# A change to a kernel

A Trainium2 kernel in Tile. Each change is traced through the code before it is run; then its result is given, and at the end why.

## The inputs

From the reference program:

~~~python
D_MODEL = 1024
BATCH = 1
SEQ = 256
DEPTH = 2
CHUNK = 64
D_MIX = D_MODEL
POOL_WINDOWS = (2, 4, 8, 16)
N_POOL_GROUPS = len(POOL_WINDOWS)
D_POOL = D_MIX // 4
POOL_GC = D_POOL // N_POOL_GROUPS
D_SGU = D_MIX // 2
SGU_HEADS = 4
SGU_HD = D_SGU // SGU_HEADS
SGU_BLOCK = 128
D_CONV = D_MIX - D_POOL - D_SGU
CONV_W = 3
D_IN = D_POOL + 2 * D_SGU + 3 * D_CONV
SPLITS = (D_POOL, D_POOL + D_SGU, D_POOL + 2 * D_SGU, D_POOL + 2 * D_SGU + D_CONV, D_POOL + 2 * D_SGU + 2 * D_CONV)
D_FF = (7 * D_MODEL) // 2
N_EXPERTS = 8
TOP_K = 2
N_DENSE = (DEPTH + 1) // 2
N_MOE = DEPTH // 2
EPS = 1e-6
kernel_name = "hybrid_pool_sgu_shortconv_moe"
_drawn_inputs = setup_inputs
def setup_inputs(seed: int = 0) -> dict:
    key = jax.random.key(seed)
    ks = jax.random.split(key, 24)
    def nrm(k, shape, scale):
        return jax.random.normal(k, shape, jnp.float32) * scale
    return {
        "x": nrm(ks[0], (BATCH, SEQ, D_MODEL), 1.0),
        "norm1_g": 1.0 + nrm(ks[1], (DEPTH, D_MODEL), 0.05),
        "w_in": nrm(ks[2], (DEPTH, D_MODEL, D_IN), D_MODEL ** -0.5),
        "pool_w": nrm(ks[3], (DEPTH, N_POOL_GROUPS, POOL_GC, POOL_GC), POOL_GC ** -0.5),
        "pool_scale": 1.0 + nrm(ks[4], (DEPTH, D_POOL), 0.1),
        "sgu_ln_g": 1.0 + nrm(ks[5], (DEPTH, D_SGU), 0.05),
        "sgu_ln_b": nrm(ks[6], (DEPTH, D_SGU), 0.02),
        "sgu_w": nrm(ks[7], (DEPTH, SGU_HEADS, SGU_BLOCK, SGU_BLOCK), SGU_BLOCK ** -0.5),
        "sgu_b": 1.0 + nrm(ks[8], (DEPTH, SGU_HEADS, SGU_BLOCK), 0.05),
        "conv_w": nrm(ks[9], (DEPTH, CONV_W, D_CONV), CONV_W ** -0.5),
        "group_g": 1.0 + nrm(ks[10], (DEPTH, D_MIX), 0.05),
        "w_out": nrm(ks[11], (DEPTH, D_MIX, D_MODEL), D_MIX ** -0.5),
        "norm2_g": 1.0 + nrm(ks[12], (DEPTH, D_MODEL), 0.05),
        "ffn_w_gate": nrm(ks[13], (N_DENSE, D_MODEL, D_FF), D_MODEL ** -0.5),
        "ffn_w_up": nrm(ks[14], (N_DENSE, D_MODEL, D_FF), D_MODEL ** -0.5),
        "ffn_w_down": nrm(ks[15], (N_DENSE, D_FF, D_MODEL), D_FF ** -0.5),
        "router_w": nrm(ks[16], (N_MOE, D_MODEL, N_EXPERTS), D_MODEL ** -0.5),
        "router_b": nrm(ks[17], (N_MOE, N_EXPERTS), 0.01),
        "moe_w_gate": nrm(ks[18], (N_MOE, N_EXPERTS, D_MODEL, D_FF), D_MODEL ** -0.5),
        "moe_w_up": nrm(ks[19], (N_MOE, N_EXPERTS, D_MODEL, D_FF), D_MODEL ** -0.5),
        "moe_w_down": nrm(ks[20], (N_MOE, N_EXPERTS, D_FF, D_MODEL), D_FF ** -0.5),
        "final_g": 1.0 + nrm(ks[21], (D_MODEL,), 0.05),
    }
def setup_inputs(seed=0):
    import zlib
    import numpy as np
    out = dict(_drawn_inputs(seed))
    spreads = {}
    factors = {'sgu_ln_b': 3.386, 'router_b': 4.577}
    for name, (base, spread) in spreads.items():
        noise = np.random.default_rng([zlib.crc32(name.encode()), seed]).standard_normal(out[name].shape)
        drawn = base * np.exp(spread * noise) if base else spread * noise
        out[name] = __import__('jax').numpy.asarray(drawn.astype(out[name].dtype))
    for name, factor in factors.items():
        out[name] = (out[name] * factor).astype(out[name].dtype)
    return out
~~~

## The kernel

This version passes the check below. Parts that the changes do not touch are left out, as marked.

~~~python
from contextlib import ExitStack
import concourse.bass as bass
import concourse.tile as tile
from concourse import mybir
from concourse._compat import with_exitstack
F32 = mybir.dt.float32
F32R = mybir.dt.float32r
BF16 = mybir.dt.bfloat16
I32 = mybir.dt.int32
AF = mybir.ActivationFunctionType
ALU = mybir.AluOpType
AX = mybir.AxisListType
PSUM = bass.MemoryType.PSUM
P = 128
D = 1024
T = 256
NB = T // P
KD = D // P
FF = 3584
NPAN = FF // 512
NE = 8
EPS = 1e-6
PAD = 16
OFF = 1000.0
NEG = -3.0e38
C_PS, C_CW, C_GA, C_GC, C_SB, C_RW = 0, 4, 16, 20, 24, 32
C_N1, C_N2 = 96, 112
C_WS = 128
N_PAR = C_WS + 2 * 4 * P
K_ID, K_IO, K_TRI, K_T8, K_SW, K_RC = 0, P, 2 * P, 3 * P, 3 * P + 64, 4 * P + 64
N_CON = K_RC
@with_exitstack
def trunk_kernel(ctx, tc, x, rows, rows_s, params, consts, pool_w, rb,
                 w_in, w_out, w_gate, w_up, w_down, m_gate, m_up, m_down, out):
    nc = tc.nc
    NRAW, NWC, NWH = 7, 5, 8
    cst = ctx.enter_context(tc.tile_pool(name="cst", bufs=1))
    wp = ctx.enter_context(tc.tile_pool(name="wp", bufs=2))
    sb = ctx.enter_context(tc.tile_pool(name="sb", bufs=2))
    mxs = ExitStack()
    mx = mxs.enter_context(tc.tile_pool(name="mx", bufs=1))
    ps = ctx.enter_context(tc.tile_pool(name="ps", bufs=4, space=PSUM))
    def bank(tag, name):
        return ps.tile([P, 512], F32, tag=tag, name=name)
    order = []
    def add_mixer(l):
        order.extend(w_in[l * 8 + i] for i in range(8))
        order.extend(w_out[l * 4 + i] for i in (1, 2, 0, 3))
# ... lines 49 to 65 left out
    def add_ffn(steps, g, u, d):
        for kind, e, n in steps:
            src = {"G": g, "U": u, "D": d}[kind]
            order.extend(src[(e * NPAN + n) * 2 + i] for i in range(2))
# ... lines 70 to 73 left out
    moe0 = 2 * len(order)
    add_ffn(moe_steps, m_gate, m_up, m_down)
    NW = len(order)
    extra = []
    HALF = (0, 2 * NW - 1)
    raws, conv, pos, slots = {}, {}, [0, 0, 0], {}
    def raw_tag(i):
        if extra:
            j = i - extra[1]
            if j < 2:
                return "xo", 2
            if (j - 2) % (NRAW + 1) == 0 and i < NW - 30:
                return "rx", 1
        return "raw", NRAW
    def w_dma(j, between=None):
        while pos[0] < min(j, NW):
            i = pos[0]
            tag, bufs = raw_tag(i)
            held = slots.setdefault(tag, [])
            if len(held) >= bufs and 2 * (held[-bufs] + 1) > pos[1]:
                return
            held.append(i)
            pool = wp if tag == "raw" else extra[0]
            t = pool.tile([P, 2048], F32, tag=tag, name=f"raw{i}", bufs=bufs)
            parts = 2 if i == 0 else 4 if i == NW - 1 else 1
            for j2 in range(parts):
                q = slice(j2 * 2048 // parts, (j2 + 1) * 2048 // parts)
                nc.sync.dma_start(t[:, q], order[i][:, q])
                if between and j2 == 0:
                    between()
            raws[i] = t
            pos[0] += 1
    def w_conv(j, eng=None):
        while pos[1] < min(j, 2 * NW):
            i = pos[1]
            w_dma(i // 2 + 1)
            r = raws[i // 2][:, (i % 2) * 1024:(i % 2 + 1) * 1024]
            h = wp.tile([P, 1024], F32R, tag="wh", name=f"wh{i}", bufs=NWH)
            lo = wp.tile([P, 1024], F32R, tag="wl", name=f"wl{i}", bufs=NWC)
            for q in [slice(0, 512), slice(512, 1024)] if i in HALF else [slice(0, 1024)]:
                nc.scalar.copy(h[:, q], r[:, q])
            e = eng or nc.vector
            cut = 704 if i >= 2 * NW - 4 else 1024
            e.tensor_tensor(lo[:, :cut], r[:, :cut], h[:, :cut].bitcast(F32), op=ALU.subtract)
            if cut < 1024:
                nc.gpsimd.tensor_tensor(lo[:, cut:], r[:, cut:], h[:, cut:].bitcast(F32), op=ALU.subtract)
            conv[i] = (h, lo)
            pos[1] += 1
            if i % 2:
                del raws[i // 2], r
    def piece(k, hold=False):
        i = pos[2]
        pos[2] += 1
        w_dma(NW)
        if hold:
            assert i < pos[1]
        else:
            w_conv(i + NWC)
        h, lo = conv.pop(i)
        return (h.rearrange("p (k n) -> p k n", k=k), lo.rearrange("p (k n) -> p k n", k=k))
    def group(k, n):
        first = pos[2]
        w_conv(first + NWC)
        return [piece(k, True) for _ in range(n)]
    def release(chain, n=NWC):
        with ExitStack() as st:
            for ins in chain:
                st.enter_context(tc.issue_after(ins.ins))
            w_conv(min(pos[2] + NWC, pos[1] + n))
    def mm3(o, xh, xl, wh, wl, start, stop):
        nc.tensor.matmul(o, xh, wh, start=start, stop=False)
        nc.tensor.matmul(o, xl, wh, start=False, stop=False)
        nc.tensor.matmul(o, xh, wl, start=False, stop=stop)
    xs = cst.tile([P, NB, D], F32, name="xs")
    con = cst.tile([P, N_CON], F32, name="con")
    par = cst.tile([P, C_WS], F32, name="par")
    rcnt = mx.tile([P, 2, T], F32, name="rcnt")
    wsT = mx.tile([P, 2, 4, P], F32, name="wsT")
    nc.sync.dma_start(xs[:, 0, :512], x[:P, :512])
    nc.scalar.dma_start(con[:, :P], consts[:, :P])
    nc.scalar.dma_start(par, params[:, :C_WS])
    w_dma(1, lambda: nc.sync.dma_start(xs[:, 0, 512:], x[:P, 512:]))
    nc.sync.dma_start(xs[:, 1], x[P:])
    w_dma(2)
    w_dma(4)
    nc.sync.dma_start(wsT, params[:, C_WS:].rearrange("p (l h i) -> p l h i", l=2, h=4))
    nc.sync.dma_start(con[:, P:], consts[:, P:K_RC])
    nc.sync.dma_start(rcnt, consts[:, K_RC:].rearrange("p (c t) -> p c t", c=2))
    def load_rows(l, eng):
        lnr = mx.tile([P, D], F32, tag="lnr", name=f"lnr{l}")
        eng.dma_start(lnr, rows[l].partition_broadcast(P))
        gbr = mx.tile([P, 512], F32, tag="gbr", name=f"gbr{l}")
        eng.dma_start(gbr, rows_s[l].partition_broadcast(P))
        return lnr, gbr
    mix_rows = [load_rows(0, nc.sync)]
    ident = con[:, K_ID:K_ID + P]
    iotam = con[:, K_IO:K_IO + P]
    swap = con[:, K_SW:K_SW + P]
    tri8 = con[:, K_T8:K_T8 + 64].rearrange("p (j i) -> p j i", j=8)
    ones = mx.tile([P, P], F32, name="ones")
    nc.vector.memset(ones, 1.0)
    mhalf = cst.tile([P, 2], F32, name="mhalf")
    nc.vector.memset(mhalf, -0.5)
    nc.scalar.copy(mhalf[:, 1:2], mhalf[:, 0:1])
    ones_b = cst.tile([P, P], BF16, name="ones_b")
    nc.vector.memset(ones_b, 1.0)
    tri_b = cst.tile([P, P], BF16, name="tri_b")
    rwg = cst.tile([P, KD, NE], F32, name="rwg")
    def load_rest():
        nc.vector.tensor_copy(tri_b, con[:, K_TRI:K_TRI + P])
        nc.gpsimd.memset(wsT[64:, :, :, :64], 0.0)
        nc.vector.tensor_tensor(scg, par[:, C_PS:C_PS + 4], par[:, C_GA:C_GA + 4], op=ALU.mult)
        nc.vector.tensor_tensor(rwg, par[:, C_RW:C_RW + 64].rearrange("p (k e) -> p k e", k=KD),
                                par[:, C_N2 + 8:C_N2 + 16].unsqueeze(2).to_broadcast([P, KD, NE]), op=ALU.mult)
    pwbd = mx.tile([P, 2, 2, P], F32, name="pwbd")
    nc.gpsimd.memset(pwbd, 0.0)
# ... lines 190 to 193 left out
    rb_t = cst.tile([P, NE], F32, name="rb_t")
    nc.gpsimd.dma_start(rb_t, rb.partition_broadcast(P))
    scg = cst.tile([P, 4], F32, name="scg")
    apad = mx.tile([P, 2, PAD + T], F32, name="apad")
    nc.gpsimd.memset(apad[:, :, :PAD], 0.0)
    s_t = mx.tile([P, 2, PAD + T], F32, name="s_t")
    nc.gpsimd.memset(s_t[:, :, :PAD], 0.0)
    t_t = mx.tile([P, 2, PAD + T], F32, name="t_t")
    nc.gpsimd.memset(t_t[:, :, :PAD], 0.0)
    def col(name):
        return sb.tile([P, 1], F32, tag="col", name=name, bufs=24)
    def t2(name, dt=F32):
        return sb.tile([P, 512], dt, tag="t2", name=name, bufs=10)
    def rstd_of(ms, name, ins=False):
        r = col(name)
        i = nc.gpsimd.tensor_tensor(r, ms, mhalf[:, :1], op=ALU.pow)
        return (r, i) if ins else r
    last_junk = []
    def stats(b, nm, ins=False):
        junk = t2(f"junk{nm}{b}", BF16)
        last_junk[:] = [junk]
        ss = [col(f"ss{nm}{b}{i}") for i in range(2)]
        for i in range(2):
            q = slice(i * 512, (i + 1) * 512)
            nc.scalar.activation(junk, xs[:, b, q], AF.Square, scale=1.0 / 32.0, accum_out=ss[i])
        tot = col(f"tot{nm}{b}")
        nc.vector.scalar_tensor_tensor(tot, ss[0], EPS, ss[1], op0=ALU.add, op1=ALU.add)
        if ins:
            return (tot, *rstd_of(tot, f"rs{nm}{b}", True))
        return tot, rstd_of(tot, f"rs{nm}{b}")
    def transpose4(src, i, nm, tag="mm"):
        pt = bank(tag, f"tr{nm}")
        for c in range(4):
            nc.tensor.transpose(pt[:, c * P:(c + 1) * P], src[:, (i * 4 + c) * P:(i * 4 + c + 1) * P], ident)
        return pt
    def split(hi, lo, pt):
        return (nc.scalar.copy(hi, pt),
                nc.vector.tensor_tensor(lo, pt, hi.bitcast(F32), op=ALU.subtract))
    def big(name, dt=F32R):
        return sb.tile([P, KD, T], dt, tag="big", name=name, bufs=4)
    def scaled_T(b, nm, c0, hT, lT):
        pts = [transpose4(xs[:, b], i, f"{nm}{b}{i}").rearrange("p (c t) -> p c t", c=4) for i in range(2)]
        xg = []
        for i in range(2):
            g = par[:, c0 + i * 4:c0 + i * 4 + 4].unsqueeze(2).to_broadcast([P, 4, P])
            t = t2(f"xg{nm}{b}{i}").rearrange("p (c t) -> p c t", c=4)
            nc.vector.tensor_tensor(t, pts[i], g, op=ALU.mult)
            xg.append(t)
        for i in range(2):
            q = (slice(None), slice(i * 4, i * 4 + 4), slice(b * P, (b + 1) * P))
            ch = split(hT[q], lT[q], xg[i])
        return ch
    def token_products(acc, hT, lT, groups, between=None):
        k0 = 0
        for gi, n in enumerate(groups):
# ... lines 249 to 258 left out
    def channel_products(acc, hT, lT):
        for c in range(2):
            wh, wl = piece(8)
            o = acc[:, c * T:(c + 1) * T]
            for k in range(KD):
                nc.tensor.matmul(o, wh[:, k], hT[:, k], start=k == 0, stop=False)
                nc.tensor.matmul(o, wh[:, k], lT[:, k], start=False, stop=False)
                nc.tensor.matmul(o, wl[:, k], hT[:, k], start=False, stop=k == KD - 1)
        return acc
    def rms_row(rss, nm, tag):
        rr = mx.tile([P, 2, T], F32, tag="rr", name=f"rr{nm}")
        prr = bank(tag, f"prr{nm}")
        for b in range(NB):
            dg = t2(f"dg{nm}{b}")[:, :P]
            nc.vector.tensor_scalar(dg, ident, rss[b], None, op0=ALU.mult)
            nc.tensor.matmul(prr[:, b * P:(b + 1) * P], ones, dg, start=True, stop=True)
        nc.scalar.copy(rr[:, 0], prr[:, :T])
        nc.scalar.activation(rr[:, 1], prr[:, :T], AF.Square)
        return rr
    def mixer(l, hT, lT, tots, rss, after):
        def token_panel(nm, tag):
            acc = [bank(tag, f"{nm}{l}{b}") for b in range(NB)]
            token_products(acc, hT, lT, (3, 1) if nm == "v" else (1, 1, 1, 1))
            return acc
        def channel_panel(nm, tag="mm"):
            return channel_products(bank(tag, f"{nm}{l}"), hT, lT).rearrange("p (c t) -> p c t", c=2)
# ... lines 285 to 291 left out
        for b in range(NB):
            st = sb.tile([P, 8], F32, tag="st", name=f"st{l}{b}")
            nc.vector.bn_stats(st[:, :6], pv[b])
            mv = sb.tile([P, 2], F32, tag="mv", name=f"mv{l}{b}")
# ... lines 296 to 307 left out
        us = []
# ... lines 309 to 337 left out
        def sh(t, n):
            return slice(PAD - n, PAD + T - n)
# ... lines 340 to 348 left out
        def group_rstd(sq, nm):
            res = []
            pss = bank("mm", f"ssq{nm}{l}")
            for b in range(NB):
                for c in range(2):
                    nc.tensor.matmul(pss[:, b * P:(b + 1) * P], sq[:, c, b * P:(b + 1) * P], ones,
                                     start=c == 0, stop=c == 1)
            for b in range(NB):
                ms = col(f"ms{nm}{l}{b}")
                nc.vector.tensor_scalar(ms, pss[:, b * P:b * P + 1], 1.0 / 256.0, EPS, op0=ALU.mult, op1=ALU.add)
                res.append(rstd_of(ms, f"r{nm}{l}{b}"))
            return res
# ... lines 361 to 369 left out
        py = bank("dn", f"py{l}").rearrange("p (c t) -> p c t", c=2)
# ... lines 371 to 383 left out
            def cw(j):
                i = C_CW + l * 6 + j * 2 + c
                return par[:, i:i + 1]
# ... lines 387 to 400 left out
        def project(acc, b, k, w, first, last):
            wh, wl = w
            tk = slice(b * P, (b + 1) * P)
            for n in range(2):
                q = slice(n * 512, (n + 1) * 512)
                mm3(acc[b][n], yT[:, k, tk], yTl[:, k, tk], wh[:, 0, q], wl[:, 0, q], first, last)
        def project_out(acc, b, r):
            for n in range(2):
                q = slice(n * 512, (n + 1) * 512)
                nc.vector.scalar_tensor_tensor(xs[:, b, q], acc[b][n], r[b], xs[:, b, q], op0=ALU.mult, op1=ALU.add)
        def accs(tag, nm):
            return [[bank(tag, f"o{nm}{l}{b}{n}") for n in range(2)] for b in range(NB)]
# ... lines 413 to 425 left out
        if l == 1:
            mxs.close()
            extra[:] = [ctx.enter_context(tc.tile_pool(name="wx", bufs=1)), pos[0]]
# ... lines 429 to 444 left out
    def dense_ffn(hT, lT, rss, after):
        gact, hTs, acc = {}, {}, {}
        rB = None
        def v(t):
            return t.rearrange("p (c t) -> p c t", c=2)
        for kind, e, n in dense_steps:
# ... lines 451 to 485 left out
            else:
# ... lines 487 to 491 left out
                for g in (1, 3) if last else (1, 1, 1, 1):
                    ws = group(1, g) if g > 1 else [piece(1)]
                    for b in range(NB):
# ... lines 495 to 502 left out
                        if last and k0 > 0:
                            with tc.high_priority():
                                for i in range(2):
                                    q = slice(i * 512, (i + 1) * 512)
# ... lines 507 to 509 left out
    posm = cst.tile([P, NB, NE, 2], F32, name="posm")
    combx = cst.tile([P, NB, NE, 2], F32R, name="combx")
    light = cst.tile([P, NE], F32, name="light")
    heavy = cst.tile([P, NE], F32, name="heavy")
    nlight = cst.tile([P, NE], F32, name="nlight")
    cnti = cst.tile([P, NE], I32, name="cnti")
    cmax = cst.tile([P, 1], I32, name="cmax")
    lg = cst.tile([P, NB, NE], F32, name="lg")
    rank = cst.tile([P, NB, NE], F32, name="rank")
    selb = cst.tile([P, NB, NE], BF16, name="selb")
    rsx = cst.tile([P, NB, 2], F32R, name="rsx")
    last_pow = []
    def route_block(b, xh, xl):
        pts = [transpose4(xs[:, b], i, f"r{b}{i}") for i in range(2)]
        xT = []
        for i in range(2):
            t = t2(f"rT{b}{i}")
            if i == 0:
                nc.scalar.copy(t, pts[i])
            else:
                nc.vector.tensor_copy(t, pts[i])
            xT.append(t.rearrange("p (c t) -> p c t", c=4))
        _, rs, pw = stats(b, "r", True)
        plt = bank("mm", f"plt{b}")
        for k in range(KD):
            nc.tensor.matmul(plt[:NE, :P], rwg[:, k], xT[k // 4][:, k % 4], start=k == 0, stop=k == KD - 1)
        lt = sb.tile([NE, P], F32, tag="lt", name=f"lt{b}")
        nc.vector.tensor_copy(lt, plt[:NE, :P])
        plb = bank("mm", f"plb{b}")
        nc.tensor.transpose(plb[:, :NE], lt, ident[:NE, :NE])
        nc.vector.scalar_tensor_tensor(lg[:, b], plb[:, :NE], rs, rb_t, op0=ALU.mult, op1=ALU.add)
        li = lg[:, b].unsqueeze(1).to_broadcast([P, NE, NE])
        lj = lg[:, b].unsqueeze(2).to_broadcast([P, NE, NE])
        gt = sb.tile([P, NE, NE], F32, tag="r64", name=f"r_gt{b}", bufs=2)
        eq = sb.tile([P, NE, NE], F32, tag="r64", name=f"r_eq{b}", bufs=2)
# ... lines 545 to 557 left out
    def keep_warm(n):
        pw = bank("dn", "warm")
        for _ in range(n):
            nc.tensor.matmul(pw, ones_b, last_junk[0], start=True, stop=True)
    def route_slots():
        pr = bank("mm", "prank")
# ... lines 564 to 574 left out
    def route_rest(pr):
        def s8(name):
            return cst.tile([P, NB, NE], F32, name=name)
        def s1(name):
            return cst.tile([P, NB, 1], F32, name=name)
        tmp, hot = s8("r_tmp"), [s8("r_o0"), s8("r_o1")]
        mx = [s1("r_m0"), s1("r_m1")]
        for r in range(2):
            nc.vector.tensor_scalar(hot[r], rank, float(r), None, op0=ALU.is_equal)
            nc.vector.tensor_tensor(tmp, hot[r], lg, op=ALU.mult)
            nc.vector.tensor_reduce(mx[r], tmp, axis=AX.X, op=ALU.add)
        ex, den, p1, p2 = s1("r_ex"), s1("r_den"), s1("r_p1"), s1("r_p2")
        nc.vector.tensor_tensor(ex, mx[1], mx[0], op=ALU.subtract)
        nc.scalar.activation(ex, ex, AF.Exp)
        nc.vector.tensor_scalar(den, ex, 1.0, None, op0=ALU.add)
        nc.vector.reciprocal(p1, den)
        nc.vector.tensor_tensor(p2, ex, p1, op=ALU.mult)
        comb = s8("r_comb")
        nc.vector.tensor_tensor(comb, hot[0], p1.to_broadcast([P, NB, NE]), op=ALU.mult)
        nc.vector.tensor_tensor(tmp, hot[1], p2.to_broadcast([P, NB, NE]), op=ALU.mult)
        nc.vector.tensor_tensor(comb, comb, tmp, op=ALU.add)
        nc.vector.tensor_copy(combx[:, :, :, 0], comb)
        nc.vector.tensor_tensor(combx[:, :, :, 1], comb, combx[:, :, :, 0].bitcast(F32), op=ALU.subtract)
        cm = cst.tile([P, 1], F32, name="r_cm")
        nc.vector.tensor_reduce(cm, pr[:, 16:24], axis=AX.X, op=ALU.max)
        nc.vector.tensor_copy(cmax, cm)
    def one_hot(p, nm):
        S = sb.tile([P, NB, 2, P], F32R, tag="S", name=f"S{nm}{p}", bufs=1)
        io = iotam.rearrange("p (h t) -> p h t", h=2).unsqueeze(1).to_broadcast([P, 2, 2, 64])
        for b in range(NB):
            nc.vector.tensor_tensor(S[:, b].rearrange("p j (h t) -> p j h t", h=2), io,
                                    posm[:, b, 2 * p:2 * p + 2].unsqueeze(3).to_broadcast([P, 2, 2, 64]),
                                    op=ALU.is_equal)
        return S
    def one_hot_T(S, e, nm):
        return slot_rest(slot_products(S, e, nm), e, nm)
    def slot_products(S, e, nm):
        j = e % 2
        pst = bank("mm", f"pst{nm}")
        for b in range(NB):
            nc.tensor.transpose(pst[:, b * P:(b + 1) * P], S[:, b, j].bitcast(F32), ident)
        for b in range(NB):
            nc.tensor.matmul(pst[:, T:T + 2], S[:, b, j], rsx[:, b], start=b == 0, stop=b == 1)
        for b in range(NB):
            nc.tensor.matmul(pst[:, T + 2:T + 4], S[:, b, j], combx[:, b, e], start=b == 0, stop=b == 1)
        return pst
    def slot_rest(pst, e, nm):
        ST = sb.tile([P, NB, P], F32R, tag="ST", name=f"ST{nm}", bufs=4)
        nc.scalar.copy(ST, pst[:, :T].rearrange("p (b t) -> p b t", b=NB))
        pv = pst[:, T:T + 4].rearrange("p (s h) -> p s h", h=2)
        rh = sb.tile([P, 2], F32, tag="rh", name=f"rh{nm}", bufs=2)
        rs = sb.tile([P, 2], F32, tag="rsl", name=f"rsl{nm}", bufs=4)
        nc.vector.tensor_copy(rh, pv[:, :, 0])
        nc.vector.tensor_tensor(rs, rh, pv[:, :, 1], op=ALU.add)
        et = sb.tile([P, P], F32, tag="et", name=f"et{nm}", bufs=1)
        nc.vector.scalar_tensor_tensor(et, swap, light[:, e:e + 1], ident, op0=ALU.mult, op1=ALU.add)
        E = sb.tile([P, P], F32, tag="E", name=f"E{nm}", bufs=4)
        nc.vector.tensor_scalar(E, et, rs[:, :1], None, op0=ALU.mult)
        return ST, rs, E
    def gather(S, xh, xl, i, X, nm, tag="mm"):
        px = gather_products(S, xh, xl, i, nm, tag)
        gather_high(px, i, X)
        gather_low(px, i, X)
    def gather_products(S, xh, xl, i, nm, tag):
        px = bank(tag, f"px{nm}{i}").rearrange("p (c j t) -> p c j t", c=2, j=2)
        for c in range(2):
            q = slice((i * 2 + c) * P, (i * 2 + c + 1) * P)
            for b in range(NB):
                r = S[:, b].rearrange("p j t -> p (j t)")
                o = px[:, c].rearrange("p j t -> p (j t)")
                nc.tensor.matmul(o, xh[:, b, q], r, start=b == 0, stop=False)
                nc.tensor.matmul(o, xl[:, b, q], r, start=False, stop=b == 1)
        return px
    def gather_high(px, i, X):
        for c in range(2):
            g = par[:, C_N2 + 8 + i * 2 + c:C_N2 + 9 + i * 2 + c]
            nc.scalar.activation(X[0][:, i * 2 + c], px[:, c], AF.Copy, scale=g)
    def gather_low(px, i, X):
        for c in range(2):
            g = par[:, C_N2 + 8 + i * 2 + c:C_N2 + 9 + i * 2 + c]
            nc.vector.scalar_tensor_tensor(X[1][:, i * 2 + c], px[:, c], g,
                                           X[0][:, i * 2 + c].bitcast(F32), op0=ALU.mult, op1=ALU.subtract)
    def fold_high(X, e):
        q = (slice(None), slice(None), e % 2, slice(64, P))
        nc.scalar.activation(X[0][q], X[0][q].bitcast(F32), AF.Copy, scale=heavy[:, e:e + 1])
    def fold_low(X, e):
        q = (slice(None), slice(None), e % 2, slice(64, P))
        nc.vector.scalar_tensor_tensor(X[0][q], X[1][q].bitcast(F32), light[:, e:e + 1], X[0][q].bitcast(F32),
                                       op0=ALU.mult, op1=ALU.add)
    def x_tiles(p, nm):
        if p % 2 and nm == "e":
            return [extra[0].tile([P, KD, 2, P], F32R, tag="xo", name=f"x{nm}{p}{i}", bufs=2) for i in range(2)]
        return [sb.tile([P, KD, 2, P], F32R, tag="big", name=f"x{nm}{p}{i}", bufs=4) for i in range(2)]
    def y_split(acc, rs, i, nm):
        yh, yl = t2(f"yh{nm}{i}", F32R), t2(f"yl{nm}{i}", F32R)
        nc.scalar.activation(yh, acc, AF.Copy, scale=rs[:, 1:2])
        nc.vector.scalar_tensor_tensor(yl, acc, rs[:, 1:2], yh.bitcast(F32), op0=ALU.mult, op1=ALU.subtract)
        return yh, yl
    def scatter(ys, i, nm):
        q = slice(i * 512, (i + 1) * 512)
        for b in range(NB):
            po = bank("mm", f"po{nm}{b}{i}")
            for m, (ST, y) in enumerate(ys):
                nc.tensor.matmul(po, ST[:, b], y[0], start=m == 0, stop=False)
                nc.tensor.matmul(po, ST[:, b], y[1], start=False, stop=m == len(ys) - 1)
            nc.vector.tensor_tensor(xs[:, b, q], po, xs[:, b, q], op=ALU.add)
    fin_row = []
    def moe(xh, xl, pr):
        gs, us, hTs, acc = {}, {}, {}, {}
        X, ST, rs, E, Sp, cnt = {}, {}, {}, {}, {}, {}
        mm = nc.tensor.matmul
        before, behind, now = {}, {}, [-1]
        def on(n, *todo):
            before.setdefault(n, []).extend(todo)
        def pe_on(n, *todo):
            behind.setdefault(n, []).extend(todo)
        def next_piece(k):
            now[0] += 1
            for f in before.pop(now[0], []):
                f()
            return piece(k)
        def piece_done():
            for f in behind.pop(now[0], []):
                f()
        def turn(e, n, s, pe, late):
            b = {}
            def turned():
                g, u = gs.pop((e, n)), us.pop((e, n))
                b["g"], b["u"] = bank("mm", f"gt{e}{n}"), bank("mm", f"ut{e}{n}")
                for src, o in ((g, b["g"]), (u, b["u"])):
                    for c in range(4):
                        q = slice(c * P, (c + 1) * P)
                        mm(o[:, q], src[:, q], E[e], start=True, stop=True)
            def silu():
                b["sg"] = t2(f"esg{e}{n}")
                nc.scalar.activation(b["sg"], b.pop("g"), AF.Silu)
            def times():
                b["h"] = t2(f"eh{e}{n}")
                nc.vector.tensor_tensor(b["h"], b.pop("u"), b.pop("sg"), op=ALU.mult)
            def high():
                b["hh"] = t2(f"ehh{e}{n}", F32R)
                nc.scalar.copy(b["hh"], b["h"])
            def low():
                b["hl"] = t2(f"ehl{e}{n}", F32R)
                nc.vector.tensor_tensor(b["hl"], b["h"], b["hh"].bitcast(F32), op=ALU.subtract)
            def fold_h():
                hh, hl, h = (b.pop(k).rearrange("p (c t) -> p c t", c=4) for k in ("hh", "hl", "h"))
                nc.vector.scalar_tensor_tensor(hh[:, :, 64:], hh[:, :, 64:].bitcast(F32), nlight[:, e:e + 1],
                                               h[:, :, 64:], op0=ALU.mult, op1=ALU.add)
                hTs[e, n] = (hh, hl)
            pe_on(s + pe, turned)
            for d, f in zip(late, (silu, times, high, low, fold_h)):
                on(s + d, f)
        def begin(p):
            Sp[p] = one_hot(p, "e")
            X[p] = x_tiles(p, "e")
        def third(e, todo):
            with tc.If(cnt[e] > 64):
                for o, a, w in todo:
                    mm(o, a, w, start=False, stop=False)
        def splits(m, i, s):
            y = {}
            def high():
                y["h"] = t2(f"yhe{m}{i}", F32R)
                nc.scalar.activation(y["h"], acc[m][i], AF.Copy, scale=rs[m][:, 1:2])
            def low():
                y["l"] = t2(f"yle{m}{i}", F32R)
                nc.vector.scalar_tensor_tensor(y["l"], acc[m][i], rs[m][:, 1:2], y["h"].bitcast(F32),
                                               op0=ALU.mult, op1=ALU.subtract)
            on(s, high)
            on(s + 1, low)
            return y
# ... lines 747 to 750 left out
                def products(b=b, o=o):
                    o["p"] = bank("mm", f"po{nm}{b}{i}")
                    for k, (m, y) in enumerate(ys):
                        mm(o["p"], ST[m][:, b], y["h"], start=k == 0, stop=False)
                        mm(o["p"], ST[m][:, b], y["l"], start=False, stop=k == len(ys) - 1)
                def add(b=b, o=o):
                    nc.vector.tensor_tensor(xs[:, b, q], o.pop("p"), xs[:, b, q], op=ALU.add)
                pe_on(s + b, products)
                on(s + b + 2, add)
        def chunk(p, i, s):
            o = {}
            def products():
                o["p"] = gather_products(Sp[p], xh, xl, i, f"e{p}", "mm")
            pe_on(s, products)
            on(s + 1, lambda: gather_high(o["p"], i, X[p]))
            on(s + 2, lambda: gather_low(o.pop("p"), i, X[p]))
        def slots(p, s):
            for j in range(2):
                e, o = 2 * p + j, {}
                def products(e=e, o=o):
                    o["p"] = slot_products(Sp[p], e, f"e{e}")
                def rest(e=e, o=o):
                    ST[e], rs[e], E[e] = slot_rest(o.pop("p"), e, f"e{e}")
                pe_on(s + 2 * j, products)
                on(s + 2 * j + 1, rest)
        with tc.high_priority():
            begin(0)
            for i in range(4):
                gather(Sp[0], xh, xl, i, X[0], "e0", "dn")
            nc.vector.tensor_scalar(heavy, light, -1.0, 1.0, op0=ALU.mult, op1=ALU.add)
            nc.vector.tensor_copy(cnti, pr[:, 16:24])
            for e in range(2):
                fold_high(X[0], e)
                fold_low(X[0], e)
        nc.vector.tensor_scalar(nlight, light, -1.0, None, op0=ALU.mult)
        for e in range(NE):
            cnt[e] = nc.values_load(cnti[0:1, e:e + 1], engines=[mybir.EngineType.PE], min_val=0, max_val=T)
        flat = [(e, n) for kind, e, n in moe_steps if kind == "G"]
        G0, U0, D0 = 0, 4, 8
        def gate_up(kind, e, n):
            p, j = e // 2, e % 2
            pp = bank("mm", f"{kind}e{e}{n}")
            todo = []
            for kh in range(4):
                wh, wl = next_piece(2)
                for k in range(2):
                    mm(pp, X[p][0][:, kh * 2 + k, j], wh[:, k], start=kh + k == 0, stop=False)
                    todo.append((pp, X[p][1][:, kh * 2 + k, j], wh[:, k]))
                for k in range(1 if kh == 3 else 2):
                    mm(pp, X[p][0][:, kh * 2 + k, j], wl[:, k], start=False, stop=False)
                if kh < 3:
                    piece_done()
            third(e, todo)
            mm(pp, X[p][0][:, KD - 1, j], wl[:, 1], start=False, stop=True)
            piece_done()
            t = t2(f"e{kind}{e}{n}")
            nc.scalar.copy(t, pp)
            (gs if kind == "G" else us)[e, n] = t
        def down(e, n):
            if n == 0:
                acc[e] = [bank("dn", f"edn{e}{i}") for i in range(2)]
            hh, hl = hTs.pop((e, n))
            todo = []
            for kk in range(4):
                wh, wl = next_piece(1)
                for i in range(2):
                    q = slice(i * 512, (i + 1) * 512)
                    mm(acc[e][i], hh[:, kk], wh[:, 0, q], start=n == 0 and kk == 0, stop=False)
                    todo.append((acc[e][i], hl[:, kk], wh[:, 0, q]))
                if kk < 3:
                    for i in range(2):
                        mm(acc[e][i], hh[:, kk], wl[:, 0, i * 512:(i + 1) * 512], start=False, stop=False)
                    piece_done()
            third(e, todo)
            for i in range(2):
                mm(acc[e][i], hh[:, 3], wl[:, 0, i * 512:(i + 1) * 512], start=False, stop=n == NPAN - 1)
            piece_done()
        def down_last(e, n):
            hh, hl = hTs.pop((e, n))
            for i in range(2):
                todo = []
                for j2 in range(2):
# ... lines 833 to 837 left out
                    for k in range(2 - j2):
                        mm(acc[e][i], hh[:, j2 * 2 + k], wl[:, k], start=False, stop=False)
                    if j2 == 0:
                        piece_done()
                third(e, todo)
                mm(acc[e][i], hh[:, 3], wl[:, 1], start=False, stop=True)
                piece_done()
                y = y_split(acc[e][i], rs[e], i, f"e{e}")
                scatter([(ST[e], y)], i, "l")
        EN = mybir.EngineType
        with tc.manual_schedule(engines={EN.PE, EN.Activation, EN.DVE, EN.SP}):
            for it, (e, n) in enumerate(flat):
                p, j = e // 2, e % 2
                s = now[0] + 1
                last = it == len(flat) - 1
                if it > 0:
                    turn(*flat[it - 1], s, G0, (G0 + 1, G0 + 2, G0 + 3, U0, U0 + 1))
                if it == 0:
                    on(s + G0 + 2, lambda: route_rest(pr))
                    slots(0, s + U0)
                if j == 1 and p + 1 < NE // 2:
                    if n == 1:
                        on(s + D0, lambda p=p: begin(p + 1))
                    elif 2 <= n < 6:
                        chunk(p + 1, n - 2, s + D0 + 1)
                    elif n == 6:
                        for m in range(2):
                            on(s + G0 + 2 + 2 * m, lambda e=e, p=p, m=m: fold_high(X[p + 1], e + 1 + m))
                            on(s + G0 + 3 + 2 * m, lambda e=e, p=p, m=m: fold_low(X[p + 1], e + 1 + m))
                        slots(p + 1, s + D0)
                if j == 1 and n == 0 and p > 0:
                    for i in range(2):
                        ys = [(m, splits(m, i, s + (U0 + 1 if i else G0 + 1))) for m in (e - 3, e - 2)]
                        scatters(ys, i, s + (D0 if i else U0), f"e{e}")
                if e == NE - 1 and n == 5:
                    fin = extra[0].tile([P, D], F32, tag="rx", name="fin", bufs=1)
                    nc.scalar.dma_start(fin, rows[2].partition_broadcast(P))
                    fin_row[:] = [fin[:, :512], fin[:, 512:]]
                gate_up("G", e, n)
                gate_up("U", e, n)
                if last:
                    turn(e, n, s, D0, (D0 + 1, D0 + 1, D0 + 2, D0 + 3, D0 + 3))
                if it > 0:
                    down(*flat[it - 1])
            for i in range(2):
                scatters([(e - 1, splits(e - 1, i, now[0] + 1 + i))], i, now[0] + 2 + i, f"e{e - 1}")
            down_last(e, n)
            for k in sorted(set(before) | set(behind)):
                for f in behind.pop(k, []) + before.pop(k, []):
                    f()
    def finish(nm):
# ... lines 889 to 899 left out
        rs = []
# ... lines 901 to 910 left out
    def overflow(xh, xl):
        cm = nc.values_load(cmax[0:1, 0:1], min_val=0, max_val=T)
        with tc.If(cm > P):
            nc.vector.tensor_scalar(posm, posm, -float(P), None, op0=ALU.add)
            for e in range(NE):
                if e % 2 == 0:
                    S = one_hot(e // 2, "v")
                    X = x_tiles(e // 2, "v")
                    for i in range(4):
                        gather(S, xh, xl, i, X, f"v{e}")
                ST, rs, _ = one_hot_T(S, e, f"v{e}")
                acc = [bank("dn", f"vdn{e}{i}") for i in range(2)]
                def conv3(src, k):
                    r = wp.tile([P, 2048], F32, tag="raw", name="vraw", bufs=NRAW)
                    nc.sync.dma_start(r, src)
                    res = []
                    for i in range(2):
                        h = wp.tile([P, 1024], F32R, tag="wh", name="vwh", bufs=NWH)
                        lo = wp.tile([P, 1024], F32R, tag="wl", name="vwl", bufs=NWC)
                        split(h, lo, r[:, i * 1024:(i + 1) * 1024])
                        res.append((h.rearrange("p (k n) -> p k n", k=k), lo.rearrange("p (k n) -> p k n", k=k)))
                    return res
# ... lines 933 to 960 left out
    def entry(nm, c0):
        hT, lT = big(f"hT{nm}"), big(f"lT{nm}")
        st = {}
        def after(b):
            with tc.high_priority():
                ch = scaled_T(b, nm, c0, hT, lT)
            st[b] = stats(b, nm)
            return ch
        return hT, lT, st, after
    def of(st, i):
        return [st[b][i] for b in range(NB)]
    hT, lT, st, after = entry("a", C_N1)
# ... lines 973 to 979 left out
    hT, lT, st, _ = nxt
    nxt = entry("c", C_N1 + 8)
    dense_ffn(hT, lT, of(st, 1), nxt[3])
    hT, lT, st, _ = nxt
    xh = sb.tile([P, NB, D], F32R, tag="big", name="xh", bufs=4)
    xl = sb.tile([P, NB, D], F32R, tag="big", name="xl", bufs=4)
    def after_r(b):
        with tc.high_priority():
            return route_block(b, xh, xl)
# ... lines 989 to 991 left out
        pr = route_slots()
# ... lines 993 to 997 left out
def kernel(**inputs):
# ... lines 999 to 1003 left out
    def up_blocks(w):
        n, _, c = w.shape
        a = w.reshape(n, 2, 4, P, c // 512, 512).transpose(0, 4, 1, 3, 2, 5)
        return cc(a).reshape(-1, P, 2048)
    def down_blocks(w):
        n, r, _ = w.shape
        a = w.reshape(n, r // 256, 2, P, 1024).transpose(0, 1, 3, 2, 4)
        return cc(a).reshape(-1, P, 2048)
    def col_blocks(w):
        return cc(w.reshape(KD, P, 2, P).transpose(1, 2, 0, 3)).reshape(1, P, 2048)
# ... lines 1014 to 1029 left out
    for c0, nm in ((C_N1, "norm1_g"), (C_N2, "norm2_g")):
        par[:, c0:c0 + 16] = f[nm].reshape(2, KD, P).transpose(2, 0, 1).reshape(P, 16)
    par[:, C_RW:C_RW + 64] = f["router_w"][0].reshape(KD, P, NE).transpose(1, 0, 2).reshape(P, 64)
    par[:, C_WS:] = f["sgu_w"].transpose(3, 0, 1, 2).reshape(P, -1)
    con = np.zeros((P, N_CON + 2 * T), np.float32)
    con[:, K_ID:K_ID + P] = np.eye(P)
    con[:, K_IO:K_IO + P] = np.arange(P) - OFF
    con[:, K_T8:K_T8 + 64] = np.tril(np.ones((8, 8)), -1).reshape(1, 64)
    con[:, K_TRI:K_TRI + P] = np.triu(np.ones((P, P)), 1)
    con[:, K_SW:K_SW + P] = np.roll(np.eye(P), 64, axis=1)
    for c in range(2):
        for h in range(2):
            win = 2 ** (1 + c * 2 + h)
            con[h * 64:(h + 1) * 64, K_RC + c * T:K_RC + (c + 1) * T] = 1.0 / np.minimum(np.arange(T) + 1, win)
    ff_gate, ff_up = (np.concatenate([col_blocks(f[n][0, :, c:c + 256]) for c in range(0, FF, 256)])
                      for n in ("ffn_w_gate", "ffn_w_up"))
    ff_gate[:2] = up_blocks(f["ffn_w_gate"][:, :, :512])
# ... lines 1047 to 1068 left out
    args = [nc.dram_tensor(k, v.shape, mybir.dt.from_np(v.dtype), kind="ExternalInput").ap()
            for k, v in arrays.items()]
    args.append(nc.dram_tensor("out_0_dram", (T, D), F32, kind="ExternalOutput").ap())
# ... lines 1072 to 1076 left out
~~~

## The check

Each version is built for the chip and then run in the instruction-level simulator with its race detector on. The run must end, and the outputs must be finite and agree with the reference within bounds. A version can fail by a data race, a semaphore race, a deadlock, NaN or inf, wrong values, a read of memory that it has not written, or a refusal by the build. The simulator fills memory that was never written with NaN and refuses most reads of bytes that still belong to an earlier tile. Tile gives a tile its slot at its first write; tiles of one tag take their slots in the order in which the code first writes them, while other ready work may be reordered; a deadlock over slots is found when the kernel is built. The race detector takes semaphore waits and drains, with what follows from them, as order. Queue order serves between TensorE's matmuls and transposes, except in the row-tile case below; on another engine it does not order a compute instruction's write after an earlier compute instruction's read, whatever the distance. It also counts as data races, when nothing orders them, two engines on one PSUM bank and 32-partition quadrant, reads included; two matmuls from different row tiles of one tiling mode into one bank and quadrant; and two Pool instructions in which different Q7 cores both read or both write the same 16 partitions, the cores being counted from each operand's start partition. A wait on an engine's compute instruction covers its earlier compute instructions. Most reads of SBUF or PSUM bytes last written under another tensor's name are refused, padding included.

## Change 1, to the kernel above

~~~diff
--- before.py
+++ after.py
@@ -27,13 +27,13 @@
 C_N1, C_N2 = 96, 112
 C_WS = 128
 N_PAR = C_WS + 2 * 4 * P
-K_ID, K_IO, K_TRI, K_T8, K_SW, K_RC = 0, P, 2 * P, 3 * P, 3 * P + 64, 4 * P + 64
+K_ID, K_IO, K_T8, K_TRI, K_RC = 0, P, 2 * P, 2 * P + 64, 3 * P + 64
 N_CON = K_RC
 @with_exitstack
 def trunk_kernel(ctx, tc, x, rows, rows_s, params, consts, pool_w, rb,
                  w_in, w_out, w_gate, w_up, w_down, m_gate, m_up, m_down, out):
     nc = tc.nc
-    NRAW, NWC, NWH = 7, 5, 8
+    NRAW, NWC, NWH = 7, 6, 8
     cst = ctx.enter_context(tc.tile_pool(name="cst", bufs=1))
     wp = ctx.enter_context(tc.tile_pool(name="wp", bufs=2))
     sb = ctx.enter_context(tc.tile_pool(name="sb", bufs=2))
@@ -128,7 +128,7 @@
         if hold:
             assert i < pos[1]
         else:
-            w_conv(i + NWC)
+            w_conv(min(i + NWC, i - (i - moe0) % 4 + NWH) if i >= moe0 else i + NWC)
         h, lo = conv.pop(i)
         return (h.rearrange("p (k n) -> p k n", k=k), lo.rearrange("p (k n) -> p k n", k=k))
     def group(k, n):
@@ -145,7 +145,8 @@
         nc.tensor.matmul(o, xl, wh, start=False, stop=False)
         nc.tensor.matmul(o, xh, wl, start=False, stop=stop)
     xs = cst.tile([P, NB, D], F32, name="xs")
-    con = cst.tile([P, N_CON], F32, name="con")
+    con = cst.tile([P, K_TRI], F32, name="con")
+    tri = mx.tile([P, P], F32, name="tri")
     par = cst.tile([P, C_WS], F32, name="par")
     rcnt = mx.tile([P, 2, T], F32, name="rcnt")
     wsT = mx.tile([P, 2, 4, P], F32, name="wsT")
@@ -157,7 +158,8 @@
     w_dma(2)
     w_dma(4)
     nc.sync.dma_start(wsT, params[:, C_WS:].rearrange("p (l h i) -> p l h i", l=2, h=4))
-    nc.sync.dma_start(con[:, P:], consts[:, P:K_RC])
+    nc.sync.dma_start(con[:, P:], consts[:, P:K_TRI])
+    nc.sync.dma_start(tri, consts[:, K_TRI:K_RC])
     nc.sync.dma_start(rcnt, consts[:, K_RC:].rearrange("p (c t) -> p c t", c=2))
     def load_rows(l, eng):
         lnr = mx.tile([P, D], F32, tag="lnr", name=f"lnr{l}")
@@ -168,7 +170,6 @@
     mix_rows = [load_rows(0, nc.sync)]
     ident = con[:, K_ID:K_ID + P]
     iotam = con[:, K_IO:K_IO + P]
-    swap = con[:, K_SW:K_SW + P]
     tri8 = con[:, K_T8:K_T8 + 64].rearrange("p (j i) -> p j i", j=8)
     ones = mx.tile([P, P], F32, name="ones")
     nc.vector.memset(ones, 1.0)
@@ -180,7 +181,7 @@
     tri_b = cst.tile([P, P], BF16, name="tri_b")
     rwg = cst.tile([P, KD, NE], F32, name="rwg")
     def load_rest():
-        nc.vector.tensor_copy(tri_b, con[:, K_TRI:K_TRI + P])
+        nc.vector.tensor_copy(tri_b, tri)
         nc.gpsimd.memset(wsT[64:, :, :, :64], 0.0)
         nc.vector.tensor_tensor(scg, par[:, C_PS:C_PS + 4], par[:, C_GA:C_GA + 4], op=ALU.mult)
         nc.vector.tensor_tensor(rwg, par[:, C_RW:C_RW + 64].rearrange("p (k e) -> p k e", k=KD),
@@ -203,7 +204,7 @@
     def col(name):
         return sb.tile([P, 1], F32, tag="col", name=name, bufs=24)
     def t2(name, dt=F32):
-        return sb.tile([P, 512], dt, tag="t2", name=name, bufs=10)
+        return sb.tile([P, 512], dt, tag="t2", name=name, bufs=8)
     def rstd_of(ms, name, ins=False):
         r = col(name)
         i = nc.gpsimd.tensor_tensor(r, ms, mhalf[:, :1], op=ALU.pow)
@@ -511,7 +512,8 @@
     combx = cst.tile([P, NB, NE, 2], F32R, name="combx")
     light = cst.tile([P, NE], F32, name="light")
     heavy = cst.tile([P, NE], F32, name="heavy")
-    nlight = cst.tile([P, NE], F32, name="nlight")
+    pad_op = cst.tile([P, 1], F32, name="pad_op")
+    sg_t, h_t = (cst.tile([P, 512], F32, name=nm) for nm in ("sg_t", "h_t"))
     cnti = cst.tile([P, NE], I32, name="cnti")
     cmax = cst.tile([P, 1], I32, name="cmax")
     lg = cst.tile([P, NB, NE], F32, name="lg")
@@ -533,7 +535,7 @@
         plt = bank("mm", f"plt{b}")
         for k in range(KD):
             nc.tensor.matmul(plt[:NE, :P], rwg[:, k], xT[k // 4][:, k % 4], start=k == 0, stop=k == KD - 1)
-        lt = sb.tile([NE, P], F32, tag="lt", name=f"lt{b}")
+        lt = sb.tile([NE, P], F32, tag="lt", name=f"lt{b}", bufs=1)
         nc.vector.tensor_copy(lt, plt[:NE, :P])
         plb = bank("mm", f"plb{b}")
         nc.tensor.transpose(plb[:, :NE], lt, ident[:NE, :NE])
@@ -626,11 +628,7 @@
         rs = sb.tile([P, 2], F32, tag="rsl", name=f"rsl{nm}", bufs=4)
         nc.vector.tensor_copy(rh, pv[:, :, 0])
         nc.vector.tensor_tensor(rs, rh, pv[:, :, 1], op=ALU.add)
-        et = sb.tile([P, P], F32, tag="et", name=f"et{nm}", bufs=1)
-        nc.vector.scalar_tensor_tensor(et, swap, light[:, e:e + 1], ident, op0=ALU.mult, op1=ALU.add)
-        E = sb.tile([P, P], F32, tag="E", name=f"E{nm}", bufs=4)
-        nc.vector.tensor_scalar(E, et, rs[:, :1], None, op0=ALU.mult)
-        return ST, rs, E
+        return ST, rs
     def gather(S, xh, xl, i, X, nm, tag="mm"):
         px = gather_products(S, xh, xl, i, nm, tag)
         gather_high(px, i, X)
@@ -681,7 +679,8 @@
     fin_row = []
     def moe(xh, xl, pr):
         gs, us, hTs, acc = {}, {}, {}, {}
-        X, ST, rs, E, Sp, cnt = {}, {}, {}, {}, {}, {}
+        X, ST, rs, Sp, cnt, many = {}, {}, {}, {}, {}, {}
+        EN = mybir.EngineType
         mm = nc.tensor.matmul
         before, behind, now = {}, {}, [-1]
         def on(n, *todo):
@@ -698,32 +697,48 @@
                 f()
         def turn(e, n, s, pe, late):
             b = {}
+            def cols(t):
+                return t.rearrange("p (c t) -> p c t", c=4)
             def turned():
                 g, u = gs.pop((e, n)), us.pop((e, n))
                 b["g"], b["u"] = bank("mm", f"gt{e}{n}"), bank("mm", f"ut{e}{n}")
                 for src, o in ((g, b["g"]), (u, b["u"])):
                     for c in range(4):
                         q = slice(c * P, (c + 1) * P)
-                        mm(o[:, q], src[:, q], E[e], start=True, stop=True)
+                        nc.tensor.transpose(o[:, q], src[:, q], ident)
+            def halves(o, src):
+                nc.vector.tensor_reduce(cols(o)[:, :, :64], src.rearrange("p (c h t) -> p c t h", c=4, h=2),
+                                        op=ALU.add, axis=AX.X)
+            def sum_g():
+                b["h"], g = sg_t, b.pop("g")
+                with tc.If(many[e] > 64) as c:
+                    nc.vector.tensor_copy(b["h"], g)
+                with c.Else():
+                    halves(b["h"], g)
             def silu():
-                b["sg"] = t2(f"esg{e}{n}")
-                nc.scalar.activation(b["sg"], b.pop("g"), AF.Silu)
+                nc.scalar.activation(b["h"], b["h"], AF.Silu)
             def times():
-                b["h"] = t2(f"eh{e}{n}")
-                nc.vector.tensor_tensor(b["h"], b.pop("u"), b.pop("sg"), op=ALU.mult)
+                u, h, us = b.pop("u"), b["h"], h_t
+                with tc.If(many[e] > 64) as c:
+                    nc.vector.tensor_tensor(us, u, h, op=ALU.mult)
+                    nc.vector.tensor_copy(pad_op, pad_op)
+                with c.Else():
+                    halves(us, u)
+                    nc.vector.tensor_tensor(cols(us)[:, :, :64], cols(us)[:, :, :64], cols(h)[:, :, :64], op=ALU.mult)
+                b["h"] = us
             def high():
                 b["hh"] = t2(f"ehh{e}{n}", F32R)
                 nc.scalar.copy(b["hh"], b["h"])
             def low():
-                b["hl"] = t2(f"ehl{e}{n}", F32R)
-                nc.vector.tensor_tensor(b["hl"], b["h"], b["hh"].bitcast(F32), op=ALU.subtract)
-            def fold_h():
-                hh, hl, h = (b.pop(k).rearrange("p (c t) -> p c t", c=4) for k in ("hh", "hl", "h"))
-                nc.vector.scalar_tensor_tensor(hh[:, :, 64:], hh[:, :, 64:].bitcast(F32), nlight[:, e:e + 1],
-                                               h[:, :, 64:], op0=ALU.mult, op1=ALU.add)
+                hh, h = cols(b.pop("hh")), cols(b.pop("h"))
+                hl = cols(t2(f"ehl{e}{n}", F32R))
+                with tc.If(many[e] > 64) as c:
+                    nc.vector.tensor_tensor(hl, h, hh.bitcast(F32), op=ALU.subtract)
+                with c.Else():
+                    nc.vector.tensor_tensor(hh[:, :, 64:], h[:, :, :64], hh[:, :, :64].bitcast(F32), op=ALU.subtract)
                 hTs[e, n] = (hh, hl)
             pe_on(s + pe, turned)
-            for d, f in zip(late, (silu, times, high, low, fold_h)):
+            for d, f in zip(late, (sum_g, silu, times, high, low)):
                 on(s + d, f)
         def begin(p):
             Sp[p] = one_hot(p, "e")
@@ -770,7 +785,7 @@
                 def products(e=e, o=o):
                     o["p"] = slot_products(Sp[p], e, f"e{e}")
                 def rest(e=e, o=o):
-                    ST[e], rs[e], E[e] = slot_rest(o.pop("p"), e, f"e{e}")
+                    ST[e], rs[e] = slot_rest(o.pop("p"), e, f"e{e}")
                 pe_on(s + 2 * j, products)
                 on(s + 2 * j + 1, rest)
         with tc.high_priority():
@@ -782,9 +797,11 @@
             for e in range(2):
                 fold_high(X[0], e)
                 fold_low(X[0], e)
-        nc.vector.tensor_scalar(nlight, light, -1.0, None, op0=ALU.mult)
+        for t in (pad_op, sg_t, h_t):
+            nc.vector.memset(t, 0.0)
         for e in range(NE):
-            cnt[e] = nc.values_load(cnti[0:1, e:e + 1], engines=[mybir.EngineType.PE], min_val=0, max_val=T)
+            cnt[e], many[e] = (nc.values_load(cnti[0:1, e:e + 1], engines=[t], min_val=0, max_val=T)
+                               for t in (EN.PE, EN.DVE))
         flat = [(e, n) for kind, e, n in moe_steps if kind == "G"]
         G0, U0, D0 = 0, 4, 8
         def gate_up(kind, e, n):
@@ -796,15 +813,15 @@
                 for k in range(2):
                     mm(pp, X[p][0][:, kh * 2 + k, j], wh[:, k], start=kh + k == 0, stop=False)
                     todo.append((pp, X[p][1][:, kh * 2 + k, j], wh[:, k]))
-                for k in range(1 if kh == 3 else 2):
-                    mm(pp, X[p][0][:, kh * 2 + k, j], wl[:, k], start=False, stop=False)
+                    if kh * 2 + k < KD - 1:
+                        mm(pp, X[p][0][:, kh * 2 + k, j], wl[:, k], start=False, stop=False)
                 if kh < 3:
                     piece_done()
             third(e, todo)
             mm(pp, X[p][0][:, KD - 1, j], wl[:, 1], start=False, stop=True)
             piece_done()
             t = t2(f"e{kind}{e}{n}")
-            nc.scalar.copy(t, pp)
+            nc.scalar.activation(t, pp, AF.Copy, scale=rs[e][:, :1])
             (gs if kind == "G" else us)[e, n] = t
         def down(e, n):
             if n == 0:
@@ -844,7 +861,6 @@
                 piece_done()
                 y = y_split(acc[e][i], rs[e], i, f"e{e}")
                 scatter([(ST[e], y)], i, "l")
-        EN = mybir.EngineType
         with tc.manual_schedule(engines={EN.PE, EN.Activation, EN.DVE, EN.SP}):
             for it, (e, n) in enumerate(flat):
                 p, j = e // 2, e % 2
@@ -853,8 +869,8 @@
                 if it > 0:
                     turn(*flat[it - 1], s, G0, (G0 + 1, G0 + 2, G0 + 3, U0, U0 + 1))
                 if it == 0:
-                    on(s + G0 + 2, lambda: route_rest(pr))
-                    slots(0, s + U0)
+                    on(s + G0, lambda: route_rest(pr))
+                    slots(0, s + G0)
                 if j == 1 and p + 1 < NE // 2:
                     if n == 1:
                         on(s + D0, lambda p=p: begin(p + 1))
@@ -876,7 +892,7 @@
                 gate_up("G", e, n)
                 gate_up("U", e, n)
                 if last:
-                    turn(e, n, s, D0, (D0 + 1, D0 + 1, D0 + 2, D0 + 3, D0 + 3))
+                    turn(e, n, s, D0, (D0 + 1, D0 + 1, D0 + 2, D0 + 2, D0 + 3))
                 if it > 0:
                     down(*flat[it - 1])
             for i in range(2):
@@ -918,7 +934,7 @@
                     X = x_tiles(e // 2, "v")
                     for i in range(4):
                         gather(S, xh, xl, i, X, f"v{e}")
-                ST, rs, _ = one_hot_T(S, e, f"v{e}")
+                ST, rs = one_hot_T(S, e, f"v{e}")
                 acc = [bank("dn", f"vdn{e}{i}") for i in range(2)]
                 def conv3(src, k):
                     r = wp.tile([P, 2048], F32, tag="raw", name="vraw", bufs=NRAW)
@@ -1036,7 +1052,6 @@
     con[:, K_IO:K_IO + P] = np.arange(P) - OFF
     con[:, K_T8:K_T8 + 64] = np.tril(np.ones((8, 8)), -1).reshape(1, 64)
     con[:, K_TRI:K_TRI + P] = np.triu(np.ones((P, P)), 1)
-    con[:, K_SW:K_SW + P] = np.roll(np.eye(P), 64, axis=1)
     for c in range(2):
         for h in range(2):
             win = 2 ** (1 + c * 2 + h)
~~~

### Trace

1. Hunks in order.
- Constants: `K_T8`=256, `K_TRI`=320, `K_RC`=448, `K_SW` gone. `NWC` goes 5 to 6 (tag `wl`).
- `piece` caps lookahead from `moe0` on.
- `con` becomes [P,320]; new `tri` [P,128] in `mx`, own DMA, read by `load_rest`.
- Tag `t2` 10 to 8, `lt` 2 to 1, `et` and `E` removed.
- `nlight` removed; `pad_op`, `sg_t`, `h_t` added in `cst`.
- `turn`: plain transposes, then DVE `If`/`Else` blocks on `many[e]`.
- New DVE `values_load`; matmuls in `gate_up` interleaved; gate/up copy scaled by `rs[e][:, :1]`.
- `route_rest` and `slots(0)` move to pieces 0-3; last `turn` offsets change; host `K_SW` write removed.

2. Constants. `con[:, P:]` has 192 columns and `consts[:, P:K_TRI]` has 128..319, also 192. `tri` takes 320..447, and `rcnt` takes from 448, 512 columns; the host array is 448+512 wide. `tri8` reads 256..319, inside `con`. `load_rest`'s call site is left out; Tile orders its copy after the DMA if it follows in code. As `wsT`, also in `mx`, is touched there too, it runs while `mx` is open. Closed for the printed lines.

3. Space per partition, change only.
- `cst`: con −1024, nlight −32, pad_op +32 (padded), sg_t and h_t +4096: +3072.
- `sb`: t2 −4096, E −2048, et −512, lt −512: −7168.
- `wp`: +4096.
- Sum: 0. After `mx` closes the peak is therefore unchanged.
- Absolute: wp 57344+32768+24576=114688; visible cst 16032; visible sb 57408; wx 3·8192=24576. Total 212704 against about 208 KiB.
- With `mx` open there is +512 for `tri`: visible mx is 23936, below wx's 24576. `mx` tiles in left-out lines could hold up to about 750 more bytes within the limit, so this total cannot be completed.

4. Weight slots: does lookahead 6 overrun `wh` (8) or `wl` (6)? At piece i=g0 of a MoE group, conversion runs to g0+6; at g0+1, g0+7; at g0+2 and g0+3, `min` gives g0+8. The eight `wh` are g0..g0+7, while `third` still needs g0..g0+3, so none needs a slot of its own group. For `wl`, index i+5 reuses the slot of i−1, whose matmuls precede in code, including the last one after `third`. At the border, conversion runs to at most moe0+6, within the cap. `group` with n=3 converts first..first+5: six `wl`, eight `wh` suffice. No cycle.

5. Raw tiles. `held[-7]` is i//2−7 when raw i//2 is wanted; 2(i//2−6) is not above i, so the early return does not fire and `raws[i // 2]` exists.

6. Algebra of `turn`. Before, the output was src[j]·rs[j] + light·src[j±64]·rs[j±64]. Now ACT scales rows by `rs[e][:, :1]` (partition = slot, as `pp` has slots on partitions), the transpose gives [column, slot], and `halves` views "p (c h t) -> p c t h" as [P,4,64,2], reduced over h to [P,4,64]. That is the same sum in the first 64 slots. For a heavy expert the copy is unsummed, matching light=0. Transposes take F32 SBUF and write F32 PSUM, four disjoint quarters of one bank; nothing accumulates, so the flags cleared by each do not matter.

7. Does the light case read unwritten bytes? `silu` and `high` cover all 512 columns while `Else` writes only the first 64 of each 128. `nc.vector.memset(t, 0.0)` for `sg_t` and `h_t` comes before the loop under the same names. Afterwards the rest holds zeros or finite values of an earlier expert; repeated silu stays finite. `low` then overwrites `hh[:, :, 64:]` with h−hh, the former result with nlight=−1. `high` on ACT and `low` on DVE touch one tile, which Tile orders.

8. `hl` is written only when `many[e] > 64`. Its readers are the entries of `todo` in `third`, under `cnt[e] > 64`. Both registers load `cnti[0:1, e:e + 1]`, which is written once by DVE. Thus hl is never read unwritten. `hl` is neither read by the `wl` matmuls nor elsewhere printed.

9. Conditional blocks. Each contains DVE work only; `c.Else()` directly follows. Instruction counts are 1/1, 2/2 (with `pad_op`) and 1/1, so either branch advances DVE equally. Is each operand legal? `tensor_tensor(us, u, h)` has one PSUM input; the second `Else` op has both inputs in SBUF, starting at partition 0; outputs are fp32, or F32R for `hh` and `hl`. `us` is local to `times`, whereas `turned` pops the outer `us`. `EN` is set at the top of `moe`, before its first use.

10. WAR on the single `sg_t` and `h_t`. Within an iteration: sum_g (piece 1), silu (2), times (3), high (4), low (5). The next sum_g comes a full iteration later; ACT's reads are cross-engine reads which Tile guards with semaphores. No cycle arises, since ACT's `high` precedes the next `times` in code, and `manual_schedule` keeps the code's order in ACT's queue and in DVE's.

11. `t2` with 8 slots, busiest iteration (j=1, n=0, p>0). Piece 1: two yh; 2: two yl; end of G: g; piece 4: hh; before 5: hl, then yh ×2 for i=1. That makes 4+1+1+1+2=9 live, one above 8. Is it a deadlock? The ninth write, on ACT, needs the first y set freed by the scatter products behind pieces 4 and 5. PE needs for these: pieces 4-5, already converted; the y tiles, written; and `mm` banks. Of the banks, G's is freed by the earlier ACT copy and gt/ut by DVE at pieces 1 and 3, leaving U, po0, po1 in four. PE therefore advances without the blocked ACT write. Then g, hh, hl, four y and u fill exactly 8; u needs no further slot, and the next g follows the down matmuls. This resolves as a stall.

12. Other `t2` moments. Ordinary iteration: g, hh, hl, u plus the earlier pair, at most 6. Tail: hh, hl, y0h, y0l, y1h and the `y_split` pair make 7. The mixer and `dense_ffn` use `t2` in left-out lines; their live count cannot be formed.

13. Iteration 0. `before[0]` runs `route_rest`, which writes `combx`; `behind[0]` runs products for e=0; `before[1]` sets `rs[0]`, and `rs[1]` comes at 3. `gate_up` first uses `rs[0]` after piece 3, so the name exists. Banks: pr, G, pst0, pst1, four at most, with pr freed in route_rest. Later pairs set `rs` at pieces 9 and 11 of n=6, before the next expert. `rsl` has 4 slots: rs0/rs1 are last used at e=3, n=0, and rs4 is written at e=3, n=6.

14. Interleave in `gate_up`: start on kh+k==0 only, `kh * 2 + k < KD - 1` leaves out k=7, and that product closes with stop. Each product appears once.

15. Last turn: transposes behind 8, sum_g and silu at 9, times and high at 10, low at 11. List order keeps dependence order, and `hTs[7,6]` exists before `down_last`. `overflow` unpacks two values, matching `return ST, rs`; it already discarded E.

16. Weighing. No printed line gives a certain fault. The riskiest new access is ACT's full-width read of `sg_t`/`h_t` in the light case, closed by the memset loop. Residual risk, first met at build: `t2` at 8 in unseen mixer and dense lines, and 512 more bytes in `mx`. The forecast is a pass.

Verdict before the run: it passes the check (chance of passing: 72 in 100).

### Result

The version passed the check. It also gave the right result on a Trainium2 chip.

## Why change 1 passed

A near version read memory that it had not written, or went out of bounds:

~~~text
RuntimeError: Attempt to read data for sbuf tensor esg00_4490 (id: 636) accessed memory that's potentially conflicting with
  - sqc1_3768 (line 205, id: 540)
~~~

From that version to this one (the hunks that bear on the fault; 6 others are left out):

~~~diff
--- before.py
+++ after.py
@@ -512,4 +514,5 @@
     heavy = cst.tile([P, NE], F32, name="heavy")
     pad_op = cst.tile([P, 1], F32, name="pad_op")
+    sg_t, h_t = (cst.tile([P, 512], F32, name=nm) for nm in ("sg_t", "h_t"))
     cnti = cst.tile([P, NE], I32, name="cnti")
     cmax = cst.tile([P, 1], I32, name="cmax")
@@ -708,5 +711,5 @@
                                         op=ALU.add, axis=AX.X)
             def sum_g():
-                b["h"], g = t2(f"esg{e}{n}"), b.pop("g")
+                b["h"], g = sg_t, b.pop("g")
                 with tc.If(many[e] > 64) as c:
                     nc.vector.tensor_copy(b["h"], g)
@@ -716,6 +719,5 @@
                 nc.scalar.activation(b["h"], b["h"], AF.Silu)
             def times():
-                u, h = b.pop("u"), b["h"]
-                us = t2(f"eus{e}{n}")
+                u, h, us = b.pop("u"), b["h"], h_t
                 with tc.If(many[e] > 64) as c:
                     nc.vector.tensor_tensor(us, u, h, op=ALU.mult)
@@ -796,5 +798,6 @@
                 fold_high(X[0], e)
                 fold_low(X[0], e)
-        nc.vector.memset(pad_op, 0.0)
+        for t in (pad_op, sg_t, h_t):
+            nc.vector.memset(t, 0.0)
         for e in range(NE):
             cnt[e], many[e] = (nc.values_load(cnti[0:1, e:e + 1], engines=[t], min_val=0, max_val=T)
~~~

The easiest place to break is the light case of `turn`. There `halves(b["h"], g)` writes `cols(o)[:, :, :64]`, 256 of 512 columns, yet `nc.scalar.activation(b["h"], b["h"], AF.Silu)` reads all 512. `high` does the same after `times`, copying all of a tile whose `Else` wrote only those 256. What keeps this right is that `sg_t` and `h_t` are `cst` tiles, each under one name for the whole kernel, and `for t in (pad_op, sg_t, h_t):` clears them before the loop. The unsummed columns then hold zeros or an earlier expert's finite values. `low` later overwrites `hh[:, :, 64:]`.

The near version took `t2(f"esg{e}{n}")` and `t2(f"eus{e}{n}")`, rotating slots, and cleared only `pad_op`. Its message names tensor `esg00_4490` on memory of `sqc1_3768`: the half that `Else` left alone still belonged to the slot's earlier tile. The reader is likely the full-width Silu, as the message names tensors and no instruction. The deciding rule, that most reads of bytes last written under another name are refused, comes from the check's statement and this message. That `eus00` would have failed next was not run.

The trace in hindsight. The forecast was right. Step 7 decided it, naming the full-width reads and the memset that closes them. Step 5 is false in part: "held[-7] is i//2−7". Once `extra` is set, every eighth raw takes tag `rx`, so for a raw-tagged tile it is i//2−8 in the steady stretch; the early return stays untaken. Step 10 is false for the tail: "The next sum_g comes a full iteration later". An iteration is 12 pieces, but the last turn's sum_g is at s+9, 8 after the one at s+1, still past `low` at s+5. The byte sums of step 3 and the nine tiles of step 11 recount correctly. Steps 2, 3, 6, 8 and 12 leaned partly on left-out lines. The result settles the doubts on `t2` at 8 and the 512 bytes in `mx`.

To carry over. When a branch writes only part of a tile that later instructions read whole, check whether the tile comes from a rotating tag or is one persistent tile cleared under its own name before the first such read.
